# A change to a kernel

A Trainium2 kernel in raw Bass. Each change is traced through the code before it is run; then its result is given, and at the end why.

## The inputs

From the reference program:

~~~python
D_MODEL = 1024
BATCH = 1
SEQ = 256
DEPTH = 2
CTX_LEN = 256
GRID_W = 64
POOL_GROUPS = 4
POOL_WINDOWS = (2, 4, 8, 16)
POOL_GROUP_DIM = 64
POOL_WIDTH = POOL_GROUPS * POOL_GROUP_DIM
NA_HEADS = 4
NA_HEAD_DIM = 64
NA_WIDTH = NA_HEADS * NA_HEAD_DIM
NA_WIN_ROWS = 8
NA_WIN_COLS = 16
NA_QCOLS = 16
NA_KCOLS = NA_QCOLS + NA_WIN_COLS
SGU_GROUPS = 4
SGU_GROUP_DIM = 64
SGU_WIDTH = SGU_GROUPS * SGU_GROUP_DIM
SGU_CHUNK = 128
MLA_HEADS = 4
MLA_Q_RANK = 256
MLA_KV_RANK = 128
MLA_NOPE_DIM = 64
MLA_ROPE_DIM = 32
MLA_V_DIM = 64
MLA_WIDTH = MLA_HEADS * MLA_V_DIM
MLA_SCALE = (MLA_NOPE_DIM + MLA_ROPE_DIM) ** -0.5
ROPE_BASE = 10000.0
ATTN_Q_BLOCK = 128
MIX_WIDTH = POOL_WIDTH + NA_WIDTH + SGU_WIDTH + MLA_WIDTH
IN_A = POOL_WIDTH
IN_B = 3 * NA_WIDTH
IN_C = 2 * SGU_WIDTH
IN_D = MLA_Q_RANK + MLA_KV_RANK + MLA_ROPE_DIM
OFF_B = IN_A
OFF_C = OFF_B + IN_B
OFF_D = OFF_C + IN_C
IN_WIDTH = OFF_D + IN_D
N_EXPERTS = 16
N_EXPERT_GROUPS = 4
TOP_K = 2
D_EXPERT = 256
~~~

The reference program's inputs, by name, type and shape:

~~~text
x: float32 [1, 256, 1024]
c: float32 [1, 1024]
ctx: float32 [1, 256, 1024]
c_ctx: float32 [1024]
ada_w: float32 [2, 1024, 6144]
ada_b: float32 [2, 6144]
norm1_g: float32 [2, 1024]
norm2_g: float32 [2, 1024]
w_in: float32 [2, 1024, 1952]
w_out: float32 [2, 1024, 1024]
pool_w: float32 [2, 4, 64, 64]
pool_s: float32 [2, 256]
na_rpb: float32 [2, 4, 15, 31]
sgu_norm_g: float32 [2, 256]
sgu_w: float32 [2, 4, 128, 128]
sgu_b: float32 [2, 4, 128]
mla_q_norm_g: float32 [2, 256]
mla_w_uq: float32 [2, 256, 384]
mla_kv_norm_g: float32 [2, 128]
mla_w_ukv: float32 [2, 128, 512]
router_w: float32 [1024, 16]
router_b: float32 [16]
moe_w_gate: float32 [2, 16, 1024, 256]
moe_w_up: float32 [2, 16, 1024, 256]
moe_w_down: float32 [2, 16, 256, 1024]
final_g: float32 [1024]
~~~

## The kernel

This version passes the check below. Parts that the changes do not touch are left out, as marked.

~~~python
from contextlib import ExitStack
import numpy as np
import concourse.bass as bass
from concourse import mybir
F32 = mybir.dt.float32
F32R = mybir.dt.float32r
ALU = mybir.AluOpType
ACT = mybir.ActivationFunctionType
AX = mybir.AxisListType
P = 128
D = 1024
KC = D // P
S = 256
T = 2 * S
DEPTH = 2
# ... lines 16 to 32 left out
BW = 256
# ... lines 34 to 41 left out
C_ID, C_ONE, C_EPS, C_COS, C_SIN, C_FLIP, C_NEGM, C_INV, C_RANK = np.cumsum(
# ... lines 43 to 93 left out
def build(nc, a, out):
    with ExitStack() as ctx:
# ... lines 96 to 175 left out
        N = Region(area_at, area_size)
# ... lines 177 to 180 left out
        nh = N.sb("nh", [P, 2, T])
        I = Region(area_at + 4096, area_size - 4096)
# ... lines 183 to 215 left out
        mod_row = nc.alloc_sbuf_tensor_at("mod_row", [P, 2, BW], F32, offset=sgu_w_at)
        gap_row = nc.alloc_sbuf_tensor_at("gap_row", [P, 2, BW], F32, offset=area_at + 16384)
        norm_row = nc.alloc_sbuf_tensor_at("norm_row", [P, 2, BW], F32, offset=h_at + 4 * KC * T + 8 * D)
# ... lines 219 to 222 left out
        h_tok = [nc.alloc_sbuf_tensor_at(f"h_tok{i}", [P, 4, D], F32R, offset=h_at + 4 * KC * T * i) for i in range(2)]
# ... lines 224 to 241 left out
        ident = const[:, C_ID:C_ID + P]
        ones = const[:, C_ONE:C_ONE + P]
        eps = const[:, C_EPS:C_EPS + 1]
        bank = [ctx.enter_context(nc.psum_tensor(f"bank{i}", [P, 512], F32)) for i in range(8)]
# ... lines 246 to 256 left out
        ada_mm, m_row, m_turn, s_mod = sem("ada_mm"), sem("m_row"), sem("m_turn"), sem("s_mod")
# ... lines 258 to 276 left out
        s_const2, s_sel, s_pos, s_more, q_tok, q_ta, q_td = (sem(n) for n in (
            "s_const2", "s_sel", "s_pos", "s_more", "q_tok", "q_ta", "q_td"))
# ... lines 279 to 304 left out
            if RAW <= n < RAW + EARLY:
                return first_in[n - RAW], 16
            return loaded[n % RAW], 16 * (n // RAW + (n < RAW or n % RAW >= EARLY))
        def wide(block):
            return block[:, :, :].rearrange("p (k g) n -> p k (g n)", k=2)
        def quad(q):
            return [(q // QUADS, 4 * (q % QUADS) + g) for g in range(4)]
        W_COLS = [6, 7, 5, 4, 0, 1, 2, 3]
        W_SLOT = [0, 1, 2, 0, 1, 0, 1, 0]
# ... lines 314 to 320 stand in the diff
        ORDER = []
        for l in range(DEPTH):
            w_in_blocks = [(l, N_ADA + b) for b in range(N_WIN)]
            w_out_blocks = [(l, N_ADA + N_WIN + b) for b in range(N_WOUT)]
            order = quad(0) + quad(1) if l == 0 else []
            for n in range(N_WIN):
                order = order + [w_in_blocks[n]]
                if l == 1 and n == 1:
                    order = order + quad(IN_GAP[0]) + quad(IN_GAP[1])
# ... lines 330 to 338 stand in the diff
            return blocks_before(l) + l * SPLIT_PER_LAYER + r - N_ADA
        def raw_index(l, r):
            for n in range(DEPTH):
                before = blocks_before(n) + n * N_MOE + sum(len(o) for o in ORDER[:n])
                if (l, r) in ORDER[n]:
                    return before + ORDER[n].index((l, r))
            assert r == N_ADA + N_WIN + N_WOUT
            return blocks_before(l) + l * N_MOE + sum(len(o) for o in ORDER[:l + 1])
        def block_cols(r):
# ... lines 348 to 356 left out
                jobs += [("mla", pair, t) for pair in range(HEADS // 2) for t in (2, 3)]
            return jobs
        SMALL = 11
        SUM_BANK = [6, 3, 7, 3, 7]
        def roots_before(i):
            return i + (3 if i > 2 else 0)
        def units_before(l):
            return sum(len(combine_units(n)) for n in range(l))
        X_BANK = [4, 5, 6, 7, 1, 2, 4, 5]
# ... lines 366 to 372 stand in the diff
        SUM_STEPS = 2
        def strips(l, c):
            return [2 * s + c % 2 for s in range(2)] if streams(l) == 2 else [c % 4]
        JOBS = 16
        MIX_ORDER = [0, 1, 2, 3, 6, 4, 5, 7]
        MIX_BANK = {0: 0, 1: 1, 4: 7, 5: 2}
        MIX_PLACE = {0: 1, 1: 2, 4: 3, 5: 4}
        def mixed_by(l, c):
            kind, pair = ("na", c - 2) if c < 4 else ("mla", c - 6)
# ... lines 382 to 411 left out
        def dealt(tokens, nt, k):
            return tokens[:, 0:nt, :].rearrange("p t (r c f) -> p t r c f", r=2, c=4)[:, :, k // 4, :, k % 4 * 32:(k % 4 + 1) * 32]
        def turned(src, width):
            return src[:, 0:width].rearrange("p (t f c) -> p t c f", c=4, f=32)
        def gate_up(block, c):
            return block[:, :, :].rearrange("p (r c) n -> p r c n", r=2)[:, :, c, :]
        def order(role, e):
            return nth(role, e // 2, e % 2)
        def rounds(eng, l, one_round, skip, finish=None, rest=None):
            first = []
            def read_first():
                eng.wait_ge(s_more, l + 1)
                first.append(eng.value_load(more[0:1, 0:1], min_val=0, max_val=1))
# ... lines 425 to 474 left out
        def _(sp):
            def free_slot(l, p):
                if p >= (RAW if l else 8):
                    bl, br = ORDER[l][p - RAW]
# ... lines 479 to 483 left out
            def load_block(l, p):
                bl, r = ORDER[l][p]
# ... lines 486 to 527 left out
            for l in range(DEPTH):
                for p in range(RAW, len(ORDER[l])):
                    if p == ORDER[l].index((l, N_ADA + (4 if l else 3))):
                        small_loads(l)
                    free_slot(l, p)
                    if l and ORDER[l][p] == (l, 4 * (IN_GAP[1] % QUADS)):
                        sp.wait_ge(q_back[1], 16)
                    load_block(l, p)
                def one_round(k, l=l):
                    m, s0, n0 = round_start(l, k)
                    def load(role, i, j):
                        q, _ = raw_place(role, i, j)
                        if k == 0 and isinstance(i, int) and nth(role, i, j) <= RAW:
                            free_slot(l, len(ORDER[l]) + nth(role, i, j) - 1)
# ... lines 542 to 561 left out
                    def store_tokens():
                        for half in range(2):
                            cs = slice(half * 512, (half + 1) * 512)
                            sp.wait_ge(q_ta, l * KC + 4 * (half + 1))
# ... lines 566 to 610 left out
        def _(pool):
# ... lines 612 to 651 left out
            for l in range(DEPTH):
# ... lines 653 to 682 left out
                if l == 0:
                    pool.wait_ge(s_bcast, 32)
                    pool.wait_ge(s_ident, 16)
                    for s in range(2):
                        ins = pool.tensor_tensor(strip_sum[:, s, :], ident[:, 64 * s:64 * s + E], ident[:, 64 * s + 32:64 * s + 32 + E], ALU.add)
                    then(ins)
                    pool.tensor_tensor(strip_sum[:, 2, :], strip_sum[:, 0, :], strip_sum[:, 1, :], ALU.add)
                pool.wait_ge(s_mod, QUADS * l + 5)
# ... lines 691 to 766 left out
        def _(act):
# ... lines 768 to 770 left out
            def split(l, r):
# ... lines 772 to 786 left out
                act.activation(w_hi[slot][:, :, 0:w], raw[n % RAW][:, :, 0:w], ACT.Copy).then_inc(split_hi, 1)
            def split_part(l, p):
# ... lines 789 to 797 left out
                ins = act.activation(w_hi[slot][:, ks, :], raw[n % RAW][:, ks, :], ACT.Copy)
                ins.then_inc(split_hi if ks.stop == KC else part_hi, 1)
            def norm(i, width, which, l):
                ns = width // S
                if i == 0:
# ... lines 803 to 805 left out
                    act.activation(fold_t[:, :, :].rearrange("p t n -> p (t n)"), bank[6][:, :], ACT.Copy).then_inc(n_fold, 1)
# ... lines 807 to 816 left out
                else:
# ... lines 818 to 826 left out
                    def fold(t):
                        act.wait_ge(n_suu, before + 2 * t + 2)
                        act.activation(fold_t[:, t, :], bank[2][:, t * P:(t + 1) * P], ACT.Copy).then_inc(n_fold, 1)
# ... lines 830 to 845 left out
                    act.wait_ge(s_ident, 16)
                if i != 2:
                    act.activation(col[:, 0:width // P], bank[SUM_BANK[i]][:, 0:width // P], ACT.Sqrt, bias=eps,
                                   scale=1.0 / (32 * D) if i == 0 else 1.0 / D).then_inc(n_root, 1)
                if i == 0:
                    split(l, N_ADA)
                if which == 1:
                    act.wait_ge(r_sc, l + 1)
                    act.activation(score[:, 0:width // P, :], score[:, 0:width // P, :], ACT.Sigmoid).then_inc(r_sg, 1)
# ... lines 855 to 861 stand in the diff
                        if k >= 2:
                            act.wait_ge(q_tok, l * KC + k - 1)
                        for s in range(ns):
                            act.activation(nh[:, k % 2, s * S:(s + 1) * S], nsq[:, k % 4, s * S:(s + 1) * S], ACT.Identity,
                                           bias=mod_of[l][:, s, 24 + k:24 + k + 1], scale=amp[:, 1, s, k:k + 1]).then_inc(n_h[i], 1)
                        if k:
                            high(k - 1)
                    high(KC - 1)
                    return
                act.wait_ge(s_mod, QUADS * l + 2)
                for k in range(KC):
# ... lines 873 to 879 left out
                    for s in range(ns):
                        act.activation(nh[:, k % 2, s * S:(s + 1) * S], nx[:, k % 2, s * S:(s + 1) * S], ACT.Identity,
                                       bias=mod_of[l][:, s, k:k + 1], scale=amp[:, 0, s, k:k + 1]).then_inc(n_h[i], 1)
                    act.wait_ge(n_h[i], ns * (k + 1))
                    act.activation(h_hi[:, k, 0:width], nh[:, k % 2, 0:width], ACT.Copy).then_inc(n_hi, 1)
# ... lines 885 to 902 left out
            for l in range(DEPTH):
                ns = streams(l)
                nt, width = 2 * ns, ns * S
                if l == 0:
                    for k in range(1, KC, 2):
                        act.wait_ge(s_xt, k + 1)
                        act.activation(x_t[:, k, :], bank[X_BANK[k]][:, :], ACT.Copy).then_inc(s_xev, 1)
# ... lines 910 to 917 left out
                for n in range(N_WIN):
# ... lines 919 to 924 left out
                    if n == 1:
                        act.activation(kv_low[:, :], bank[2][:, :], ACT.Copy)
# ... lines 927 to 933 left out
                    if n == 5:
                        for c in range(2):
                            last = act.activation(q_na[:, c, 0:width], bank[2 + c][:, 0:width], ACT.Copy, scale=NA_SCALE)
# ... lines 937 to 939 left out
                    if n == 2:
                        act.wait_ge(s_wt, l + 1)
                        act.activation(sgu_wt[:, :, :].rearrange("p g n -> p (g n)"), bank[5][:, :], ACT.Copy).then_inc(s_wte, 1)
# ... lines 943 to 947 left out
                    if n == 4:
                        for pair in range(2):
                            act.wait_ge(s_up, l * 7 + pair + 1)
                            for h2 in range(2):
                                ins = act.activation(q_mla[0:NOPE, 2 * pair + h2, 0:width], bank[4 + pair][NOPE * h2:NOPE * h2 + NOPE, 0:width],
                                                     ACT.Copy, scale=MLA_SCALE)
                            ins.then_inc(s_qe, 1)
                        if ns == 2:
                            act.wait_ge(s_up, l * 7 + 3)
                            for h in range(HEADS):
                                ins = act.activation(q_mla[NOPE:QK, h, S:T], bank[6][ROPE * h:ROPE * h + ROPE, S:T], ACT.Copy, scale=MLA_SCALE)
                            ins.then_inc(s_qe, 1)
                    if n == 6:
                        act.wait_ge(s_up, l * 7 + 5)
                        act.activation(k_mla[0:NOPE, 0, :], bank[4][0:NOPE, :], ACT.Copy)
                        act.activation(k_mla[0:NOPE, 1, :], bank[4][NOPE:P, :], ACT.Copy).then_inc(s_ke, 1)
                    if n == 6:
                        act.wait_ge(s_bias, 3 * l + 1)
                        act.wait_ge(s_go, l + 1)
                        act.activation(flip[:, :], const[:, C_FLIP:C_FLIP + P], ACT.Copy)
                        act.activation(bias_hi[:, :, :, :], na_bias[:, :, :, :], ACT.Copy).then_inc(s_bias, 1)
                    if n == 7:
                        act.activation(v_na[:, 0:2, :].rearrange("p t n -> p (t n)"), bank[2][:, :], ACT.Copy).then_inc(proj_ea, 1)
                        act.wait_ge(s_up, l * 7 + 6)
                        act.activation(k_mla[0:NOPE, 2, :], bank[4][0:NOPE, :], ACT.Copy)
                        act.activation(k_mla[0:NOPE, 3, :], bank[4][NOPE:P, :], ACT.Copy).then_inc(s_ke, 1)
                        act.wait_ge(s_up, l * 7 + 7)
                        act.activation(v_mla[:, 0:2, :].rearrange("p t n -> p (t n)"), bank[5][:, :], ACT.Copy)
                        act.activation(v_mla[:, 2:4, :].rearrange("p t n -> p (t n)"), bank[6][:, :], ACT.Copy).then_inc(s_ve, 1)
# ... lines 977 to 980 left out
                for i in range(n_jobs + 2):
# ... lines 982 to 989 left out
                    if 1 <= i <= n_jobs:
# ... lines 991 to 993 left out
                        act.activation(prob[q % 3][:, 0, 0:nk], prob[q % 3][:, 0, 0:nk], ACT.Copy,
                                       scale=stat[:, q % 4, 2, 0:1]).then_inc(t_na, 1)
                    if i >= 2:
# ... lines 997 to 1001 left out
                        act.activation(prob_t[q % 2][:, 0, 0:nkt, :].rearrange("p k n -> p (k n)"), bank[4][:, 0:nkt * P],
                                       ACT.Copy).then_inc(t_pa, 1)
# ... lines 1004 to 1006 left out
                for c in MIX_ORDER:
# ... lines 1008 to 1014 left out
                    act.activation(h_hi[:, c, 0:width], src, ACT.Identity if c < 2 else ACT.Copy, scale=scale).then_inc(m_hi, 1)
                act.dma_start(const2[:, :], a["const2"]).then_inc(s_const2, 16)
                def split_expert(l, k, role, i, j, last=False):
# ... lines 1018 to 1028 left out
                    act.activation(w_hi[slot][:, :, :], raw[q][:, :, :], ACT.Copy).then_inc(split_hi, 1)
# ... lines 1030 to 1034 left out
                def one_round(k, at_end=None, l=l):
                    m, s0, n0 = round_start(l, k)
                    def rows_out(i, j):
# ... lines 1038 to 1040 left out
                        act.activation(y_sb[par][:, 0:512], bank[6][:, :], ACT.Copy)
                        act.activation(y_sb[par][:, 512:1024], bank[7][:, :], ACT.Copy).then_inc(q_ya, 1)
                    def first_rows(half):
                        act.wait_ge(x_first_mm, half + 1)
                        act.activation(x_row[0][:, half * 512:(half + 1) * 512], bank[6 + half][:, :], ACT.Copy).then_inc(x_first, 1)
                    def tokens_in(i, j, half=None):
# ... lines 1047 to 1051 left out
                        for b in range(2) if half is None else (half,):
                            ins = act.activation(xg_hi[:, 4 * b:4 * b + 4, sl],
                                                 bank[2 * (j % 2) + b][:, :].rearrange("p (c n) -> p c n", n=SLOTS), ACT.Copy)
                        ins.then_inc(x_first_hi if half == 0 else x_hi, 1)
                    def step(i, j, e):
                        if e is None or 2 <= e < E:
                            rows_out(i, j - 2)
                        if e is None or 1 <= e <= E:
# ... lines 1060 to 1063 left out
                            act.activation(ht_hi[(j - 1) % 2][:, :, :].rearrange("p f n -> p (f n)"), bank[5][:, 0:2 * SLOTS],
                                           ACT.Copy).then_inc(q_th, 1)
# ... lines 1066 to 1098 left out
                def dense_round(k, at_end=None, l=l):
                    m, s0, n0 = round_start(l, k)
                    for e in range(E + 1):
                        if e == E - 1 and at_end:
                            at_end()
                        if e < 2:
                            for half in range(2):
                                act.wait_ge(g_hi, DENSE + 4 * k + 2 * e + half + 1)
                                for b in range(2):
                                    ins = act.activation(pair_hi[e][:, 4 * half + 2 * b:4 * half + 2 * b + 2, :].rearrange("p k n -> p (k n)"),
                                                         bank[2 * half + b][:, :], ACT.Copy)
# ... lines 1110 to 1114 left out
                        if e == 1:
                            act.wait_ge(d_tp, k + 1)
                            act.activation(onehot_t[:, 0:2, :].rearrange("p g n -> p (g n)"), bank[6][:, :], ACT.Copy).then_inc(d_ta, 1)
                        if e >= 1:
# ... lines 1119 to 1121 left out
                            act.wait_ge(used, (order(2, e - 3) if e >= 3 else 0) + s0)
                            act.activation(ht_hi[(e - 1) % 2][:, :, :].rearrange("p f n -> p (f n)"), bank[5][:, 0:2 * SLOTS],
                                           ACT.Copy).then_inc(q_th, 1)
# ... lines 1125 to 1128 left out
                        if e < E:
                            act.wait_ge(used, order(1, e) + s0)
# ... lines 1131 to 1134 left out
                def dense_rows(g, k, l=l):
# ... lines 1136 to 1138 left out
                    for n in range(2):
                        if g == 3 and n == 0:
                            act.wait_ge(d_half, k + 1)
                        else:
                            act.wait_ge(used, order(2, 4 * g + 3) + s0)
                        act.activation(y_hi[:, n * 512:(n + 1) * 512], bank[6 + n][:, :], ACT.Copy).then_inc(d_yh, 1)
# ... lines 1145 to 1154 left out
        def _(pe):
# ... lines 1156 to 1166 left out
            def rows_of(dst, column, n):
                for t in range(n):
                    ap = column[:, t:t + 1].to_broadcast([P, P])
                    ins = pe.transpose(dst[:, t * P:(t + 1) * P], ap, ident)
                return ins
            def modulate_rows(q, dst, k):
                l, j = quad(q)[k // 2]
                if k % 2 == 0:
                    pe.wait_ge(*landed(raw_index(l, j)))
                for g in range(4):
                    ins = pe.matmul(dst[32 * g:32 * g + 32, 0:BW], c_pad[:, k, :], wide(raw_of(l, j))[:, k % 2, g * BW:(g + 1) * BW],
                                    start=(k == 0), stop=(k == KC - 1))
                if k == KC - 1:
                    ins.then_inc(ada_mm, 1)
            def modulate(q, dst):
                for k in range(KC):
                    modulate_rows(q, dst, k)
            def turn(q, dst):
                pe.wait_ge(m_row, q + 1)
                rows = rows_buffer(q)
                for c in range(2):
                    ins = pe.transpose(dst[:, BW + c * P:BW + (c + 1) * P], rows[:, q % 2, c * P:(c + 1) * P], ident)
                ins.then_inc(m_turn, 1)
            def norm(i, width):
                n = width // P
                if i == 0:
# ... lines 1193 to 1202 left out
                    for k in range(4):
                        modulate_rows(1, bank[START_BANK[1]], k)
# ... lines 1205 to 1208 left out
                    turn(0, bank[START_BANK[0]])
# ... lines 1210 to 1212 left out
                if i == 0:
                    for k in range(4, KC):
                        modulate_rows(1, bank[START_BANK[1]], k)
                    turn(1, bank[START_BANK[1]])
            def combine(l, u):
# ... lines 1218 to 1226 left out
                for c in range(4):
                    k = 4 * half + c
                    ins = pe.transpose(bank[4 + u % 3][:, c * P:(c + 1) * P], y_back[:, t, 0, k * P:(k + 1) * P], ident)
# ... lines 1230 to 1253 left out
            def tile_row(t):
                pe.wait_ge(n_rstd, roots_before(2) + t + 1)
                pe.transpose(bank[7][:, t * P:(t + 1) * P], rstd[:, t:t + 1].to_broadcast([P, P]), ident).then_inc(n_bc, 1)
            gate_and_up = bank[4][:, :].rearrange("p (r n) -> p r n", r=2)
            pe.wait_ge(s_ident, 16)
            def rest(k):
                for c in range(KC):
                    pe.wait_ge(d_x, KC * (k - 1) + c + 1)
                    for t in range(2):
                        ins = pe.transpose(tile_half(t, c // 4)[:, (c % 4) * P:(c % 4 + 1) * P], x_t[:, c, t * P:(t + 1) * P], ident)
                    ins.then_inc(f_y, 1)
            for l in range(DEPTH):
                ns = streams(l)
                nt, width = 2 * ns, ns * S
                if l == 0:
                    pe.wait_ge(s_xin, 64)
                    for k in range(KC):
                        if k >= 6:
                            pe.wait_ge((s_xevd, s_xev)[k % 2], 1)
                        for t in range(4):
                            ins = pe.transpose(bank[X_BANK[k]][:, t * P:(t + 1) * P], x_tok[t][:, k * P:(k + 1) * P], ident)
                        ins.then_inc(s_xt, 1)
                    pe.wait_ge(s_vecin, 32)
                    pe.transpose(bank[0][:, 0:112], raw_vec[0][0:112, :], ident[0:112, 0:112])
                    pe.transpose(bank[0][:, 112:N_VEC], raw_vec[1][0:N_VEC - 112, :], ident[0:N_VEC - 112, 0:N_VEC - 112]).then_inc(s_xt, 1)
                else:
                    modulate(IN_GAP[0], bank[GAP_BANK[0]])
                    turn(IN_GAP[0], bank[GAP_BANK[0]])
# ... lines 1282 to 1284 left out
                    modulate(IN_GAP[1], bank[GAP_BANK[1]])
# ... lines 1286 to 1308 left out
                def after_block(n, l=l):
                    if n == 2:
                        pe.wait_ge(s_small, l * (16 * SMALL) + 16 * SMALL)
                        for g in range(4):
                            ins = pe.transpose(bank[5][:, g * P:(g + 1) * P], sgu_w[:, g, :], ident)
                        ins.then_inc(s_wt, 1)
                        pe.wait_ge(proj_ea, l * 6 + 2)
                        if l:
                            pe.wait_ge(s_mod, IN_GAP[1] + 1)
# ... lines 1318 to 1357 left out
                if l == 0:
                    pe.wait_ge(s_mod, 2)
                for n in range(N_WIN):
# ... lines 1361 to 1368 left out
                    def between(n=n):
                        if l and n == 2:
                            turn(IN_GAP[1], bank[GAP_BANK[1]])
                        if n - 1 in AFTER_BLOCK[l]:
                            turn(AFTER_BLOCK[l][n - 1], bank[7])
# ... lines 1374 to 1400 left out
                    if n in AFTER_BLOCK[l]:
                        q = AFTER_BLOCK[l][n]
                        if q > min(AFTER_BLOCK[l].values()):
                            pe.wait_ge(s_mod, q)
# ... lines 1405 to 1408 left out
                def scores(i, l=l):
# ... lines 1410 to 1415 left out
                    if i == jobs.index(("mla", 0, 0)):
# ... lines 1417 to 1435 left out
                def turn_prob(q, l=l):
# ... lines 1437 to 1439 left out
                    for hd in range(2):
# ... lines 1441 to 1443 left out
                        for kt in range(4 if jobs[q][2] < 2 else 2):
                            ins = pe.transpose(bank[4 + hd][:, kt * P:(kt + 1) * P], prob[q % 3][:, hd, kt * P:(kt + 1) * P], ident)
# ... lines 1446 to 1460 left out
                def mix(c, l=l, nt=nt, width=width):
# ... lines 1462 to 1464 left out
                    else:
                        for t in range(nt):
                            ins = pe.transpose(dst[:, t * P:(t + 1) * P], sgu_v[:, t, (c % 2) * P:(c % 2 + 1) * P], ident)
# ... lines 1468 to 1471 left out
                for i in range(n_jobs + 3):
# ... lines 1473 to 1478 left out
                    if i == 0 and 7 in AFTER_BLOCK[l]:
                        turn(AFTER_BLOCK[l][7], bank[7])
                    if i == 1:
                        pe.wait_ge(s_mod, IN_ATTENTION[l])
                        modulate(IN_ATTENTION[l], bank[7])
                    if i == 2:
                        turn(IN_ATTENTION[l], bank[7])
                    if i == n_jobs:
                        pe.wait_ge(s_pool, l + 1)
                        pe.wait_ge(s_mod, IN_ATTENTION[l] + 1)
                        pe.wait_ge(t_ex, 2 * (j0 + n_jobs - 1))
                        mix(0)
                        mix(1)
                        mix(4)
# ... lines 1493 to 1498 stand in the diff
                                        start=(c < 4 // ns), stop=(c >= KC - 4 // ns))
                    return ins
                for b in range(N_WOUT):
                    r = N_ADA + N_WIN + b
                    wait_split(l, r)
                    s = slot_of(r)
                    for c in range(2):
                        for n, k in enumerate(MIX_ORDER):
                            if b == 0 and c == 0:
# ... lines 1508 to 1510 left out
                        if b == N_WOUT - 1 and c == 0:
# ... lines 1512 to 1516 left out
                            for t in range(nt):
                                pe.matmul(bank[0][:, t * E:(t + 1) * E], col[0:E, 56 + t // 2:57 + t // 2].to_broadcast([E, P]),
                                          ident[0:E, 0:E], start=True, stop=True)
                    ins.then_inc(used, 1)
                    if b == 2:
                        pe.wait_ge(s_rw, l + 1)
                        pe.wait_ge(o_ev, l * KC + 4)
                        for c in range(4):
                            router_strips(c)
                        for k in range(KC):
                            ins = pe.matmul(bank[0][0:E, 0:2], rw_in[:, k, :], mod_of[l][:, :, 24 + k], start=(k == 0), stop=(k == KC - 1))
                        ins.then_inc(r_cs, 1)
                pe.wait_ge(n_acc, (l + 1) * 6)
# ... lines 1530 to 1535 stand in the diff
                def strip_sums(l=l, nt=nt):
                    pe.wait_ge(r_le, l + 1)
                    for t in range(nt):
# ... lines 1539 to 1546 stand in the diff
                    chosen, ne = (sel, E) if l < DEPTH - 1 else (grank, 4)
                    pe.matmul(bank[0][:, 0:nt * ne], const2[:, C2_TRI:C2_TRI + P], chosen[:, 0:nt, :], start=True, stop=False,
                              skip_group_check=True)
                    for d in range(1, nt + 1):
                        ins = pe.matmul(bank[0][:, d * ne:(nt + 1) * ne], ones, chosen[:, 0:nt + 1 - d, :], start=False, stop=(d == nt),
                                        skip_group_check=True)
                    ins.then_inc(s_pos, 1)
                for k in range(KC):
# ... lines 1555 to 1573 stand in the diff
                    else:
                        pe.wait_ge(q_td, 8 if half else 6)
                def one_round(k, at_end=None, l=l, nt=nt):
                    m, s0, n0 = round_start(l, k)
                    def first_rows(half):
                        pe.wait_ge(q_p, 1)
                        for t in range(nt):
                            ins = pe.matmul(bank[6 + half][:, :], onehot[:, t, 0:SLOTS].bitcast(F32), h_full[:, t, half * 512:(half + 1) * 512],
                                            start=(t == 0), stop=(t == nt - 1))
# ... lines 1583 to 1592 left out
                    def tokens(i, j, half=None):
# ... lines 1594 to 1597 left out
                        for b in range(2) if half is None else (half,):
                            for c in range(4):
                                ins = pe.transpose(bank[2 * (j % 2) + b][:, c * SLOTS:(c + 1) * SLOTS],
                                                   x_row[j % 2][:, (4 * b + c) * P:(4 * b + c + 1) * P], ident)
# ... lines 1602 to 1613 left out
                                ins = product(bank[6 + n][:, :], ht_hi[j % 2][:, f, :], ht_lo[j % 2][:, f, :],
                                              wh[:, f, cs], wl[:, f, cs], f == 0, f == 1)
                        ins.then_inc(used, 1)
                    def step(i, j, e):
                        if e is None or e >= 2:
                            down(i, j - 2, e if e is None else e - 2)
                        if e is None or 1 <= e <= E:
                            pe.wait_ge(q_m, 2 * i + (m * E + j))
                            if m or e != 1:
# ... lines 1623 to 1629 stand in the diff
                        if e is None or 0 < e < E - 1:
                            if j == 1 and (e is None or e < E - 4):
                                pe.wait_ge(i_row, i + (m * (E // 2) + 3))
                            tokens(i, j + 1)
                        if e is None or e < E:
                            for role in range(2):
                                pe.wait_ge(split_lo, nth(role, i, j) + s0)
                                if role == 0:
                                    if m or e != 0:
                                        pe.wait_ge(q_m, 2 * i + (m * E + j))
                                    if e == 0 and k == 0:
                                        pe.wait_ge(x_first_hi, 1)
                                        pe.wait_ge(x_first_lo, 1)
                                    else:
                                        pe.wait_ge(x_hi, 2 * i + (m * E + j + 1))
                                        pe.wait_ge(x_lo, 2 * i + (m * E + j + 1))
                                if role == 1 and e == 0:
                                    if k == 0:
                                        tokens(0, 0, 1)
# ... lines 1649 to 1656 stand in the diff
                                    sl = slice((j % 2) * SLOTS, (j % 2 + 1) * SLOTS)
# ... lines 1658 to 1671 stand in the diff
                    tokens(0, 0, None if k else 0)
                    if k == 0:
                        first_rows(1)
                        row_numbers(1, bank[2])
                    steps(pe, step, 2, k, at_end, 4)
                def skip(k, n, l=l):
                    m, s0, n0 = round_start(l, k)
                    pe.wait_ge(used, s0)
                    pe.sem_inc(used, N_MOE * n)
                    for sem_ in (g_hi, g_lo, q_t):
                        pe.sem_inc(sem_, E * n)
                def dense_round(k, at_end=None, l=l, nt=nt):
                    m, s0, n0 = round_start(l, k)
                    def gather(i, part):
                        for half in range(2):
# ... lines 1687 to 1692 left out
                            for c in range(4 * half, 4 * half + 4):
                                for t in range(nt):
                                    ins = pe.matmul(bank[c // 2][:, (c % 2) * 2 * SLOTS:(c % 2 + 1) * 2 * SLOTS],
                                                    h_tok[part][:, t, c * P:(c + 1) * P],
# ... lines 1697 to 1702 left out
                    for e in range(E + 1):
# ... lines 1704 to 1714 left out
                        if e == 1:
                            for g in range(4):
                                for t in range(nt):
                                    ins = pe.transpose(bank[6 + g // 2][:, (g % 2) * S + t * P:(g % 2) * S + (t + 1) * P],
                                                       onehot_g[:, t, g * SLOTS:(g + 1) * SLOTS].bitcast(F32), ident)
# ... lines 1720 to 1726 left out
                        if e >= 1:
# ... lines 1728 to 1733 left out
                            for f in range(2):
                                ins = pe.transpose(bank[5][:, f * P:(f + 1) * P], hid_m[:, f * P:(f + 1) * P], ident)
                            ins.then_inc(q_t, 1)
                        if e < E:
                            for role in range(2):
                                pe.wait_ge(split_lo, order(role, e) + s0)
# ... lines 1740 to 1749 left out
                def dense_down(e, k, l=l):
                    m, s0, n0 = round_start(l, k)
                    pe.wait_ge(split_lo, order(2, e) + s0)
# ... lines 1753 to 1792 left out
        def _(dve):
# ... lines 1794 to 1816 left out
            def take_rows(q, src):
                dve.wait_ge(ada_mm, q + 1)
                if q >= 2:
                    dve.wait_ge(m_turn, q - 1)
                rows = rows_buffer(q)
                dve.tensor_copy(rows[:, q % 2, :], src[:, 0:BW]).then_inc(m_row, 1)
            def take_modulation(q, src):
                dve.wait_ge(m_turn, q + 1)
                l, v = q // QUADS, q % QUADS
                m = v * KC
                for s in range(2):
                    ins = dve.tensor_tensor(mod_of[l][:, s, m:m + KC].rearrange("p (g c) -> p g c", c=2),
                                            src[:, BW:2 * BW].rearrange("p (c g r) -> p g c r", c=2, r=32)[:, :, :, s],
                                            vec[:, V_ADAB + 48 * l + m:V_ADAB + 48 * l + m + KC].rearrange("p (g c) -> p g c", c=2), ALU.add)
                if v in (1, 4):
                    then(ins)
                    gain = V_N1 if v == 1 else V_N2
                    for s in range(2):
                        ins = dve.scalar_tensor_tensor(amp[:, v // 4, s, :], mod_of[l][:, s, m:m + KC], 1.0,
                                                       vec[:, gain + KC * l:gain + KC * (l + 1)], ALU.add, ALU.mult)
                ins.then_inc(s_mod, 1)
                dve.wait_ge(s_mod, q + 1)
            def norm(i, width, before_modulation=None):
# ... lines 1840 to 1842 left out
                if i == 0:
                    take_rows(0, bank[START_BANK[0]])
# ... lines 1845 to 1850 left out
                def low(k):
                    dve.wait_ge(n_hi, i // 2 * KC + k + 1)
                    dve.tensor_tensor(h_lo[:, k, 0:width], nh[:, k % 2, 0:width], h_hi[:, k, 0:width].bitcast(F32),
# ... lines 1854 to 1905 left out
            for l in range(DEPTH):
# ... lines 1907 to 1915 left out
                else:
                    for r in range(HL - 1):
                        split(l, N_ADA + r)
                    take_rows(IN_GAP[0], bank[GAP_BANK[0]])
                    take_modulation(IN_GAP[0], bank[GAP_BANK[0]])
# ... lines 1921 to 1927 left out
                def before_modulation():
                    take_modulation(0, bank[START_BANK[0]])
                    take_rows(1, bank[START_BANK[1]])
                    take_modulation(1, bank[START_BANK[1]])
                norm(2 * l, T, None if l else before_modulation)
                if l:
                    take_rows(IN_GAP[1], bank[GAP_BANK[1]])
# ... lines 1935 to 1938 left out
                for n in range(N_WIN):
                    if l and n == 2:
                        take_modulation(IN_GAP[1], bank[GAP_BANK[1]])
                    if n - 1 in AFTER_BLOCK[l]:
                        take_modulation(AFTER_BLOCK[l][n - 1], bank[7])
# ... lines 1944 to 2010 left out
                    if n in AFTER_BLOCK[l]:
                        take_rows(AFTER_BLOCK[l][n], bank[7])
# ... lines 2013 to 2021 left out
                def low_mix(c):
                    n = MIX_ORDER.index(c)
# ... lines 2024 to 2033 left out
                for i in range(n_jobs + 2):
                    if i == 1 and 7 in AFTER_BLOCK[l]:
                        take_modulation(AFTER_BLOCK[l][7], bank[7])
                    if i == 2:
                        take_rows(IN_ATTENTION[l], bank[7])
                    if i == 3:
                        take_modulation(IN_ATTENTION[l], bank[7])
# ... lines 2041 to 2108 left out
                dve.wait_ge(r_lt, l + 1)
                dve.tensor_copy(logit_t[:, :], bank[1][:, 0:S]).then_inc(r_le, 1)
                i = 2 * l + 1
                dve.wait_ge(n_root, roots_before(i) + 1)
                dve.reciprocal(rstd[:, 0:nt], col[:, 0:nt]).then_inc(n_rstd, 1)
                dve.wait_ge(n_bc, roots_before(i) + 1)
                def scaled(k):
                    if k >= 4:
                        dve.wait_ge(n_h[i], ns * (k - 3))
# ... lines 2118 to 2124 stand in the diff
                ne = E if l < DEPTH - 1 else 4
                def take_positions():
                    dve.wait_ge(s_pos, l + 1)
                    then(dve.tensor_copy(placed[:, 0:nt + 1, 0:ne], bank[0][:, 0:(nt + 1) * ne].rearrange("p (t e) -> p t e", e=ne)))
                    dst, of = (sl, se) if l < DEPTH - 1 else (slot_g[:, :, :], grank[:, 0:nt, :])
                    then(dve.scalar_tensor_tensor(dst, placed[:, 0:nt, 0:ne], 1.0, of, ALU.add, ALU.mult))
                    then(dve.tensor_scalar(dst, dst, -1.0, None, ALU.add))
                    if l < DEPTH - 1:
                        one_hot(0)
# ... lines 2134 to 2191 left out
                    then(dve.tensor_tensor(four(se), four(rk), by_group, ALU.mult))
                if l < DEPTH - 1:
                    rows_of_choices()
                    take_positions()
                else:
                    for k in LOW_FIRST:
                        low(k)
                    take_positions()
                    for k in LOW_LATER:
# ... lines 2201 to 2206 stand in the diff
                split_expert(l, 0, 1, 0, 0)
                def further_rounds_and_rows(l=l, nt=nt, ne=ne, se=se, cm=cm, ro=ro, ga=ga):
                    then(dve.tensor_reduce(col[:, 60:61], placed[:, nt, 0:ne], AX.X, ALU.max))
                    for k in range(1, ROUNDS[l]):
                        ins = dve.tensor_scalar(col[:, 60 + k:61 + k], col[:, 60:61], k * SLOTS + 0.5, None, ALU.is_gt)
                    then(ins)
                    dve.tensor_copy(more[:, 0:ROUNDS[l] - 1], col[:, 61:60 + ROUNDS[l]]).then_inc(s_more, 1)
                def one_round(k, at_end=None, l=l):
                    m, s0, n0 = round_start(l, k)
# ... lines 2216 to 2225 left out
                        ins.then_inc(x_first_lo if half == 0 else x_lo, 1)
                    def step(i, j, e):
                        if e is None or 1 <= e <= E:
                            dve.wait_ge(q_th, 2 * i + (m * E + j))
                            p = (j - 1) % 2
                            dve.tensor_tensor(ht_lo[p][:, :, :].rearrange("p f n -> p (f n)"), bank[5][:, 0:2 * SLOTS],
                                              ht_hi[p][:, :, :].rearrange("p f n -> p (f n)").bitcast(F32), ALU.subtract).then_inc(q_tl, 1)
                        if e is None or 1 <= e < E:
                            split_expert(l, k, 2, i, j - 1)
# ... lines 2235 to 2243 stand in the diff
                            dve.wait_ge(q_s, 2 * i + (m * E + j + 1))
                            dve.wait_ge(q_t, 2 * i + (m * E + j))
                            dve.wait_ge(i_row, i + (k * (E // 2) + 1))
                            dve.scalar_tensor_tensor(hid_m[:, :], bank[4][:, FE:2 * FE], gate_slot[:, bass.ds(2 * i + j, 1)], hid_g[:, :],
                                                     ALU.mult, ALU.mult).then_inc(q_m, 1)
                        if j == 0 and (e is None or e < E - 4):
                            row_numbers(k, i + 2, bank[0])
                        if e is None or e < E - 1:
                            split_expert(l, k, 1, i, j + 1)
                    if k:
                        row_numbers(k, 0, bank[0])
                        split_expert(l, k, 0, 0, 0)
# ... lines 2256 to 2261 stand in the diff
                        further_rounds_and_rows()
                        tokens_in(0, 0, 1)
                    steps(dve, step, 2, k, at_end, 4)
                def skip(k, n, l=l):
                    m, s0, n0 = round_start(l, k)
                    dve.wait_ge(used, s0)
                    dve.sem_inc(split_lo, N_MOE * n)
                    dve.sem_inc(q_p, E // 2 * n)
                    for sem_ in (x_lo, q_m, q_tl):
# ... lines 2271 to 2362 left out
~~~

## The check

Each version is built for the chip and then run in the instruction-level simulator with its race detector on. The run must end, and the outputs must be finite and agree with the reference within bounds. A version can fail by a data race, a semaphore race, a deadlock, NaN or inf, wrong values, a read of memory that it has not written, or a refusal by the build. The simulator fills memory that was never written with NaN and refuses most reads of bytes that still belong to an earlier tile.

## Change 1, to the kernel above

~~~diff
--- before.py
+++ after.py
@@ -314,7 +314,7 @@
         OUT_SLOT = [0, 1, 2, 1]
         AFTER_BLOCK = [{2: 2, 3: 3, 4: 4, 5: 5, 6: 6}, {}]
         IN_ATTENTION = [7, 11]
-        IN_NORM, NORM_BANK = 8, 5
+        IN_NORM, NORM_BANK = [8, None], 5
         IN_GAP, GAP_BANK = [9, 10], [0, 6]
         SPLIT_AFTER = [{1: (3,)}, {1: (3,), 2: (4,), 3: (5,), 4: (6,), 5: (7,)}]
         SPLIT_FIRST = [{3: 4, 4: 5, 5: 6, 6: 7}, {}]
@@ -330,9 +330,9 @@
                 if n in AFTER_BLOCK[l]:
                     order = order + quad(AFTER_BLOCK[l][n])
             order = order + quad(IN_ATTENTION[l]) + w_out_blocks
-            ORDER.append(order if l else order + quad(IN_NORM))
+            ORDER.append(order + quad(IN_NORM[l]) if IN_NORM[l] else order)
         def rows_buffer(q):
-            return norm_row if q == IN_NORM else gap_row if q in IN_GAP else mod_row
+            return norm_row if q in IN_NORM else gap_row if q in IN_GAP else mod_row
         def streams(l):
             return 2 if l < DEPTH - 1 else 1
         def split_index(l, r):
@@ -366,7 +366,7 @@
         START_BANK = [0, 3]
         FIRST_PART = [3, 1]
         PARTS = 4
-        TOK_BANK = [4, 5, 6, 1, 2, 3, 7, 4]
+        TOK_BANK = [[4, 6, 1, 2, 3, 4, 7, 2], [4, 5, 6, 1, 2, 3, 7, 4]]
         LOW_FIRST, LOW_LATER = [0, 3, 4, 5], [1, 2, 6, 7]
         SPLIT_THIRD = 5
         SQUARE_AT = [0, 1, 2, 3, 1, 2, 3, 1]
@@ -855,7 +855,7 @@
                     def high(k):
                         act.wait_ge(q_tok, l * KC + k + 1)
                         tokens = h_full if l < DEPTH - 1 else h_tok[0]
-                        act.activation(dealt(tokens, width // P, k), turned(bank[TOK_BANK[k]], width), ACT.Copy).then_inc(q_ta, 1)
+                        act.activation(dealt(tokens, width // P, k), turned(bank[TOK_BANK[l][k]], width), ACT.Copy).then_inc(q_ta, 1)
                     act.wait_ge(s_mod, QUADS * l + 5)
                     for k in range(KC):
                         act.wait_ge(n_x, i * KC + k + 1)
@@ -1493,6 +1493,11 @@
                     if i == n_jobs + 1:
                         pe.wait_ge(t_ex, 2 * (j0 + n_jobs))
                         mix(5)
+                def norm_step(k, l=l):
+                    if IN_NORM[l]:
+                        if k == 0:
+                            pe.wait_ge(s_mod, IN_NORM[l])
+                        modulate_rows(IN_NORM[l], bank[NORM_BANK], k)
                 def router_strips(c, l=l, ns=ns):
                     for s, g in enumerate(strips(l, c)):
                         ins = pe.matmul(bank[1][32 * g:32 * g + E, 0:S], rwa[:, c, s, :], x_t[:, c, s * S:(s + 1) * S],
@@ -1530,6 +1535,7 @@
                 column_sums(bank[3], nsq[:, 0, :], 0, nt, False).then_inc(n_suc, 1)
                 pe.wait_ge(o_ev, l * KC + 7)
                 router_strips(6)
+                norm_step(0)
                 pe.wait_ge(n_sqc, (l + 1) * KC)
                 column_sums(bank[3], nsq[:, SQUARE_AT[7], :], 7, nt, True).then_inc(n_suc, 1)
                 router_strips(7).then_inc(r_lt, 1)
@@ -1539,8 +1545,11 @@
                         ins = pe.matmul(bank[2][:, t * E:(t + 1) * E], logit_t[:, (t % 2) * P:(t % 2 + 1) * P],
                                         strip_sum[:, t // 2 if ns == 2 else 2, :], start=True, stop=True)
                     ins.then_inc(r_lg, 1)
+                norm_step(1)
                 norm(2 * l + 1, width)
                 strip_sums()
+                norm_step(2)
+                norm_step(3)
                 def positions(l=l, nt=nt):
                     pe.wait_ge(s_const2, 16 * (l + 1))
                     pe.wait_ge(s_sel, l + 1)
@@ -1555,19 +1564,15 @@
                     pe.wait_ge(n_h[2 * l + 1], ns * (k + 1))
                     if k == 6:
                         pe.wait_ge(n_x, (2 * l + 2) * KC)
-                    if k == 7:
-                        pe.wait_ge(q_td if l == DEPTH - 1 else q_ta, 1)
+                    if TOK_BANK[l][k] in TOK_BANK[l][0:k]:
+                        pe.wait_ge(q_td if l == DEPTH - 1 else q_ta, TOK_BANK[l].index(TOK_BANK[l][k]) + 1)
                     for t in range(nt):
-                        ins = pe.transpose(bank[TOK_BANK[k]][:, t * P:(t + 1) * P], nh[:, k % 2, t * P:(t + 1) * P], ident)
+                        ins = pe.transpose(bank[TOK_BANK[l][k]][:, t * P:(t + 1) * P], nh[:, k % 2, t * P:(t + 1) * P], ident)
                     ins.then_inc(q_tok, 1)
                     if k == KC - 3:
                         positions()
-                    if l == 0 and k >= 3:
-                        if k == 3:
-                            pe.wait_ge(q_ta, 2)
-                        modulate_rows(IN_NORM, bank[NORM_BANK], k - 3)
-                if l == 0:
-                    modulate_rows(IN_NORM, bank[NORM_BANK], KC - 3)
+                    if k < 4:
+                        norm_step(4 + k)
                 def wait_copies(part, half, l=l):
                     if part == 0:
                         pe.wait_ge(q_ta, l * KC + 4 * (half + 1))
@@ -1623,7 +1628,7 @@
                                 pe.wait_ge(q_th, 2 * i + (m * E + j - 1))
                                 pe.wait_ge(q_tl, 2 * i + (m * E + j - 1))
                             if e == 1 and k == 0:
-                                pe.wait_ge(s_mod, IN_NORM + 1)
+                                pe.wait_ge(s_mod, IN_NORM[0] + 1)
                             for f in range(2):
                                 ins = pe.transpose(bank[5][:, f * P:(f + 1) * P], hid_m[:, f * P:(f + 1) * P], ident)
                             ins.then_inc(q_t, 1)
@@ -1649,8 +1654,6 @@
                                     pe.wait_ge(i_row, m * (E // 2) + 2)
                                     tokens(i, j + 1)
                                     if k == 0:
-                                        modulate_rows(IN_NORM, bank[NORM_BANK], KC - 2)
-                                        modulate_rows(IN_NORM, bank[NORM_BANK], KC - 1)
                                         pe.wait_ge(x_hi, 1)
                                         pe.wait_ge(x_lo, 1)
                                 for c in range(4 * role, 4 * role + 4):
@@ -1658,14 +1661,14 @@
                                     ins = product(gate_and_up, xg_hi[:, c, sl], xg_lo[:, c, sl],
                                                   gate_up(w_hi[role], c % 4), gate_up(w_lo[role], c % 4), c == 0, c == KC - 1)
                                 ins.then_inc(used, 1)
-                        if k == 0 and e == 0:
-                            turn(IN_NORM, bank[NORM_BANK])
                         if j == 0 and (e is None or e < E - 4):
                             row_numbers(i + 2, bank[0])
                     if k == 0:
                         pe.wait_ge(q_ta, KC)
                         first_rows(0)
                     row_numbers(0, bank[0])
+                    if k == 0:
+                        turn(IN_NORM[l], bank[NORM_BANK])
                     if k:
                         row_numbers(1, bank[2])
                     pe.wait_ge(i_row, m * (E // 2) + 1)
@@ -2118,7 +2121,7 @@
                     dve.tensor_tensor(nsq[:, k % 4, 0:width], x_t[:, k, 0:width], bank[7][:, 0:width], ALU.mult).then_inc(n_x, 1)
                 def low(k):
                     dve.wait_ge(q_ta, l * KC + k + 1)
-                    dve.tensor_tensor(dealt(h_tok[1], nt, k), turned(bank[TOK_BANK[k]], width),
+                    dve.tensor_tensor(dealt(h_tok[1], nt, k), turned(bank[TOK_BANK[l][k]], width),
                                       dealt(h_tok[0], nt, k).bitcast(F32), ALU.subtract).then_inc(q_td, 1)
                 se, sl, ro, ga = sel[:, 0:nt, :], slot[:, 0:nt, :], row[:, 0:nt, :], gates[:, 0:nt, :]
                 rk, cm = rank[:, 0:nt, :], cmp[:, 0:nt, :]
@@ -2201,6 +2204,7 @@
                         low(k)
                 if l < DEPTH - 1:
                     one_hot(1)
+                    take_rows(IN_NORM[l], bank[NORM_BANK])
                     row_numbers(0, 0, bank[0])
                 else:
                     gates_of_tokens()
@@ -2235,9 +2239,6 @@
                         if e is None or e < E - 1:
                             tokens_in(i, j + 1)
                             split_expert(l, k, 0, i, j + 1)
-                        if k == 0 and e == 0:
-                            take_rows(IN_NORM, bank[NORM_BANK])
-                            take_modulation(IN_NORM, bank[NORM_BANK])
                         if e == E - 1:
                             split_expert(l, k, 2, i, j, last=True)
                         if e is None or e < E:
@@ -2256,6 +2257,8 @@
                         split_expert(l, k, 1, 0, 0)
                     if k:
                         row_numbers(k, 1, bank[2])
+                    if k == 0:
+                        take_modulation(IN_NORM[l], bank[NORM_BANK])
                     tokens_in(0, 0, None if k else 0)
                     if k == 0:
                         row_numbers(0, 1, bank[2])
~~~

### Trace

1. The hunks in order.
 - `IN_NORM` becomes `[8, None]`. `ORDER` and `rows_buffer` follow it.
 - `TOK_BANK` becomes one list per layer. Layer 0 gets `[4,6,1,2,3,4,7,2]` and layer 1 keeps the old list. ACT `high` and DVE `low` index it by `l`.
 - PE gains `norm_step(k)`, called with 0 after `router_strips(6)`, 1 before `norm`, 2 and 3 after `strip_sums()`, and 4+k in token steps k=0..3. It writes bank 5, columns 0:256.
 - The wait at k==7 becomes a wait at every repeated bank. The modulate calls at k>=3 and in `step`, and the `q_ta` 2 wait, go.
 - `turn` moves out of step e=0 to just after `row_numbers(0, bank[0])`.
 - DVE `take_rows` moves after `one_hot(1)`. `take_modulation` moves before `tokens_in(0, 0, ...)`.

2. Do the names work with `None`? `order + quad(IN_NORM[l]) if IN_NORM[l] else order` gives layer 0 the same order as before and layer 1 none. `q in IN_NORM` is true only for q=8. The late wait reads `IN_NORM[0] + 1` = 9. The new `turn(IN_NORM[l], ...)` would break with `None`, but only if `one_round` runs at layer 1. The old body did the q=8 turn without a layer guard, `first_rows` reads `h_full`, and `high` writes `h_full` only when `l < DEPTH - 1`. Layer 1 has `dense_round`. The selecting line is left out, yet all printed text puts `one_round(0)` at layer 0.

3. Are all eight rows of the quad multiplied once, in order? Steps 0, 1, 2, 3, then 4, 5, 6, 7 at k=0..3. `start` falls at k=0, `stop` and `ada_mm` at k=7. That is eight calls, and `ada_mm` reaches 9. Even k waits for blocks 0..3 of the quad, which are the last loads of `ORDER[0]`. Their slots are released by earlier splits or modulations, all issued before these PE steps; the body of `free_slot` is left out.

4. Does another group disturb the sum in bank 5? The Trainium skill's page on PSUM says a `first_mm` clears bits over its own 2 KiB bank in the quadrants it writes. Between steps 0 and 7 PE writes bank 3 (column sums), 1 (router), 2 (`strip_sums`), 7 (norm broadcast), and tokens in 4, 6, 1, 2. Bank 5 has left the layer 0 token list, so the sum is intact. Positions at k=5 use bank 0.

5. Is bank 5 free at `norm_step(0)`? Attention used 4+hd, and the w_out products follow, whose bank choice is left out. The preceding wait is `pe.wait_ge(o_ev, l * KC + 7)`, so seven of eight outputs have been evacuated. Only output 7 landing in bank 5 would collide. With four rotating banks from 4, output 5 sits in bank 5 and is covered; with three, output 7 would sit there. The printed lines do not decide it, so this stays a residual risk. The wait `s_mod` 8 is met by `take_modulation(7)` at i=3 of attention.

6. Token banks, layer 0.
 - k=0, bank 4, as before.
 - k=1, bank 6: formerly taken at k=2. `n_h` comes from ACT after `n_x` and the root, after the squares of all outputs, so the evacuations are over.
 - k=2, bank 1: the router logits were copied by DVE with `r_le`, and `strip_sums` waited for it.
 - k=3, bank 2: the logits are turned into `score`, and ACT waits `r_sc` before its first `n_h`. The DVE reading lines are left out, but `r_sc` announces the finished score.
 - k=4, bank 3: ACT's Sqrt read it before `n_h`.
 - k=5, bank 4 repeats: `index(4)+1` = 1, so `q_ta` 1 is `high(0)`.
 - k=6, bank 7: `n_x` 16 means all eight `scaled` reads are done.
 - k=7, bank 2 repeats: index 3, so `q_ta` 4 is `high(3)`.
 
 Layer 1 repeats only bank 4 at k=7 and waits `q_td` 1. `LOW_FIRST` begins with 0, so that is `low(0)`. Unchanged.

7. Can the k=5 or k=7 wait cycle with ACT? ACT at k issues nh(k) after `q_tok` k-1, then `high(k-1)`. By `n_h` for k=5, `high(0)` to `high(3)` have been issued and need only tokens up to 3. By k=7, `high(3)` is also past. No cycle.

8. The handshake for q=8. DVE `take_rows` waits `ada_mm` 9 and `m_turn` 7. PE's last modulate comes at token step 3, before `positions()`, and DVE has already waited `s_pos`. It raises `m_row` to 9. PE passes `q_ta` 8, `first_rows(0)` (wait `q_p` 1), `row_numbers(0)`, then `turn` on `m_row` 9. DVE runs `row_numbers(0, 0, bank[0])` before `take_modulation`, and PE's counterpart precedes `turn`; DVE's wait on `m_turn` 9 therefore needs nothing later in DVE's queue. PE's `i_row`, `tokens` and second `row_numbers` come after `turn`. No cycle shows; the body of `row_numbers` is left out.

9. The bytes of `norm_row`: offset h_at + 16384 + 8192, first 1024 bytes since q%2 is 0. These lie in the old h_lo and h_tok[1] area. The w_out readers precede `s_pos` on PE, which DVE waited for. Could `high` be writing `h_full` there? `high` writes `h_full` where layer 1 has `h_tok[0]`, so it likely has the bytes of `h_tok[0]`, below those of `norm_row`, so they are disjoint. A buffer live only between the two placements would be needed for harm; none is printed.

10. Bank 5 after the move: DVE reads 0:256, then `m_row`, then PE writes 256:512, then `m_turn`, then DVE reads and gives `s_mod` 9. The next PE write to bank 5 is the `hid_m` transpose at e=1, which waits `s_mod` 9. Each pair is ordered, also by bank.

11. Did removed blocks order something else? `row_numbers(2, bank[0])` at e=0 follows waits on `x_first_hi` and `x_first_lo`, the readers of bank 0. `tokens(i, j+1)` in banks 2 and 3 follows `i_row` 2. `first_rows(0)` in bank 6 and `row_numbers(1, bank[2])` follow `q_ta` 8, covering the new k=1 and k=7 banks. Expert loads after the quad gain only earlier slots. The result goes to `mod_of[1]` columns 16:24, next to columns 8:16, which quad 7 had already written.

12. Weighing: no printed line yields a fault. The riskiest new access is the first matmul of `norm_step(0)` into bank 5, closed by `o_ev` 7 if the last w_out output lies elsewhere. Next is bank 2 at k=7, closed by `q_ta` 4. The forecast is a pass, with a small remainder for a bank race.

Verdict before the run: it passes the check (chance of passing: 80 in 100).

### Result

The version passed the check. It also gave the right result on a Trainium2 chip.

## Why change 1 passed

A near version failed with a data race:

~~~text
PsumBankConflict: PSUM bank conflict (core 0): PE WRITE(bank1) and the earlier DVE READ(bank1) both use PSUM bank 1, partitions 0-31, and nothing orders them: the earlier instruction is DVE instruction #649 and engine PE is only synchronized with DVE instructions through #647.
Prior Instruction I-14460 : DVE TensorTensor wait:S[q_ta]>=11 out=[dt.float32r@h_tok1_157_set+64:[[4096, 128], [1024, 2], [128, 4], [1, 32]]] in=[dt.float32@bank1_set:[[512, 128], [128, 2], [1, 4], [4, 32]], dt.float32@h_tok0_156_set+64:[[4096, 128], [1024, 2], [128, 4], [1, 32]]] op=AluOpType.subtract  update:S[q_td]++1
[cut]
~~~

From that version to this one:

~~~diff
--- before.py
+++ after.py
@@ -367,5 +367,5 @@
         FIRST_PART = [3, 1]
         PARTS = 4
-        TOK_BANK = [4, 6, 1, 2, 3, 4, 7, 2]
+        TOK_BANK = [[4, 6, 1, 2, 3, 4, 7, 2], [4, 5, 6, 1, 2, 3, 7, 4]]
         LOW_FIRST, LOW_LATER = [0, 3, 4, 5], [1, 2, 6, 7]
         SPLIT_THIRD = 5
@@ -856,5 +856,5 @@
                         act.wait_ge(q_tok, l * KC + k + 1)
                         tokens = h_full if l < DEPTH - 1 else h_tok[0]
-                        act.activation(dealt(tokens, width // P, k), turned(bank[TOK_BANK[k]], width), ACT.Copy).then_inc(q_ta, 1)
+                        act.activation(dealt(tokens, width // P, k), turned(bank[TOK_BANK[l][k]], width), ACT.Copy).then_inc(q_ta, 1)
                     act.wait_ge(s_mod, QUADS * l + 5)
                     for k in range(KC):
@@ -1565,14 +1565,8 @@
                     if k == 6:
                         pe.wait_ge(n_x, (2 * l + 2) * KC)
-                    if k == 5:
-                        pe.wait_ge(q_ta, l * KC + 1)
-                        if l == DEPTH - 1:
-                            pe.wait_ge(q_td, 1)
-                    if k == 7:
-                        pe.wait_ge(q_ta, l * KC + 4)
-                        if l == DEPTH - 1:
-                            pe.wait_ge(q_td, 2)
+                    if TOK_BANK[l][k] in TOK_BANK[l][0:k]:
+                        pe.wait_ge(q_td if l == DEPTH - 1 else q_ta, TOK_BANK[l].index(TOK_BANK[l][k]) + 1)
                     for t in range(nt):
-                        ins = pe.transpose(bank[TOK_BANK[k]][:, t * P:(t + 1) * P], nh[:, k % 2, t * P:(t + 1) * P], ident)
+                        ins = pe.transpose(bank[TOK_BANK[l][k]][:, t * P:(t + 1) * P], nh[:, k % 2, t * P:(t + 1) * P], ident)
                     ins.then_inc(q_tok, 1)
                     if k == KC - 3:
@@ -2128,5 +2122,5 @@
                 def low(k):
                     dve.wait_ge(q_ta, l * KC + k + 1)
-                    dve.tensor_tensor(dealt(h_tok[1], nt, k), turned(bank[TOK_BANK[k]], width),
+                    dve.tensor_tensor(dealt(h_tok[1], nt, k), turned(bank[TOK_BANK[l][k]], width),
                                       dealt(h_tok[0], nt, k).bitcast(F32), ALU.subtract).then_inc(q_td, 1)
                 se, sl, ro, ga = sel[:, 0:nt, :], slot[:, 0:nt, :], row[:, 0:nt, :], gates[:, 0:nt, :]
~~~

The easiest break is the token bank list. Layer 0 must keep bank 5 free for the `norm_step` sum, but layer 1 depends on the old order, so `TOK_BANK` has one list per layer. The rule comes from the code, and the message shows its breach.

At layer 1, DVE runs `low` for `LOW_FIRST` = [0, 3, 4, 5], then `take_positions()`, then [1, 2, 6, 7]. The old list puts the early four in banks 4, 1, 2 and 3. The dense gather writes `bank[c // 2]`, banks 0 to 3. `wait_copies` for part 0 waits only for `q_ta`, the ACT copies.

The near version used [4, 6, 1, 2, 3, 4, 7, 2] for both layers. Step 2 then sits in bank 1 and its `low(2)` runs late. The message's DVE subtract waits `q_ta` >= 11 = 8 + 2 + 1, which is `low(2)` reading bank 1, and PE was ordered only through #647 while this is #649. The PE write is likely the first gather half; the printed message does not name it.

The index change in `high`, `low` and the transpose restores the old layer 1 placement. The Trainium skill's PSUM page makes such a bank overlap between two engines a hardware error.

The trace in hindsight. Step 6 decided it for layer 0, bank by bank. For layer 1 it stopped at "Unchanged", which is true but does not say what the old order protects: the gather into banks 0 to 3 before the late `low` copies. Step 2 (choice of round), step 5 (w_out banks, "With four rotating banks"), step 6 (readers of the logits), step 8 (`row_numbers` body) and step 9 (extent of `h_full`, "so they are disjoint") rested on left-out lines or a guess. The pass shows that the checker found no fault at those places. It settles the doubts of steps 5 and 9 for the simulator, and the separate chip run gave right results.

To carry over. When a PSUM bank order is shared by layers that free the banks differently, recheck per layer which late reader of each bank the next writer's wait covers, including writers after the loop, and not only repeats inside the list.
